# A change to a kernel

A Trainium2 kernel in raw Bass. Each change is traced through the code before it is run; then its result is given, and at the end why.

## The inputs

From the reference program:

~~~python
D_MODEL = 1024
BATCH = 1
SEQ = 256
DEPTH = 2
HEAD_DIM = 64
N_HEADS_SB = 8
N_HEADS_RET = 8
N_HEADS_SWA = 16
N_KV_SWA = 4
WINDOW = 128
Q_BLOCK = 128
RET_CHUNK = 128
ROPE_THETA = 10000.0
N_GROUPS = 4
EXPERTS_PER_GROUP = 8
N_EXPERTS = N_GROUPS * EXPERTS_PER_GROUP
TOP_K_IN_GROUP = 2
D_EXPERT = 512
MOE_BLOCK = 256
EPS = 1e-6
W_SB = N_HEADS_SB * HEAD_DIM
W_RET = N_HEADS_RET * HEAD_DIM
IN_AB = 3 * W_SB + 4 * W_RET
OUT_AB = W_SB + W_RET
W_Q_SWA = N_HEADS_SWA * HEAD_DIM
W_KV_SWA = N_KV_SWA * HEAD_DIM
IN_C = W_Q_SWA + 2 * W_KV_SWA
N_EVEN = (DEPTH + 1) // 2
N_ODD = DEPTH // 2
kernel_name = 'hybrid_sb_retnet_swa_hmoe'
_drawn_inputs = setup_inputs
def setup_inputs(seed: int = 0) -> dict:
    key = jax.random.key(seed)
    ks = jax.random.split(key, 20)
    f32 = jnp.float32
    nrm = lambda k, shape, fan_in: jax.random.normal(k, shape, f32) * (fan_in ** -0.5)
    return {
        'x': jax.random.normal(ks[0], (BATCH, SEQ, D_MODEL), f32),
        'attn_norm_g': 1.0 + 0.02 * jax.random.normal(ks[1], (DEPTH, D_MODEL), f32),
        'ffn_norm_g': 1.0 + 0.02 * jax.random.normal(ks[2], (DEPTH, D_MODEL), f32),
        'w_in_ab': nrm(ks[3], (N_EVEN, D_MODEL, IN_AB), D_MODEL),
        'w_out_ab': nrm(ks[4], (N_EVEN, OUT_AB, D_MODEL), OUT_AB),
        'ret_gn_g': 1.0 + 0.02 * jax.random.normal(ks[5], (N_EVEN, W_RET), f32),
        'w_in_c': nrm(ks[6], (N_ODD, D_MODEL, IN_C), D_MODEL),
        'b_in_c': 0.02 * jax.random.normal(ks[7], (N_ODD, IN_C), f32),
        'sinks': 0.5 * jax.random.normal(ks[8], (N_ODD, N_HEADS_SWA), f32),
        'w_out_c': nrm(ks[9], (N_ODD, W_Q_SWA, D_MODEL), W_Q_SWA),
        'b_out_c': 0.02 * jax.random.normal(ks[10], (N_ODD, D_MODEL), f32),
        'w_group': nrm(ks[11], (DEPTH, D_MODEL, N_GROUPS), D_MODEL),
        'w_expert_router': nrm(ks[12], (DEPTH, D_MODEL, N_EXPERTS), D_MODEL),
        'w_gate': nrm(ks[13], (DEPTH, N_EXPERTS, D_MODEL, D_EXPERT), D_MODEL),
        'w_up': nrm(ks[14], (DEPTH, N_EXPERTS, D_MODEL, D_EXPERT), D_MODEL),
        'w_down': nrm(ks[15], (DEPTH, N_EXPERTS, D_EXPERT, D_MODEL), D_EXPERT),
        'final_norm_g': 1.0 + 0.02 * jax.random.normal(ks[16], (D_MODEL,), f32),
    }
def setup_inputs(seed=0):
    import zlib
    import numpy as np
    out = dict(_drawn_inputs(seed))
    spreads = {}
    factors = {'sinks': 4.896, 'final_norm_g': 2.864}
    for name, (base, spread) in spreads.items():
        noise = np.random.default_rng([zlib.crc32(name.encode()), seed]).standard_normal(out[name].shape)
        drawn = base * np.exp(spread * noise) if base else spread * noise
        out[name] = __import__('jax').numpy.asarray(drawn.astype(out[name].dtype))
    for name, factor in factors.items():
        out[name] = (out[name] * factor).astype(out[name].dtype)
    return out
~~~

## The kernel

This version passes the check below. Parts that the changes do not touch are left out, as marked.

~~~python
from contextlib import ExitStack
import numpy as np
import concourse.bass as bass
from concourse import mybir
F32 = mybir.dt.float32
I32 = mybir.dt.int32
ALU = mybir.AluOpType
ACT = mybir.ActivationFunctionType
AX_X = mybir.AxisListType.X
P = 128
D = 1024
S = 256
NB = S // P
KD = D // P
HD = 64
HALF = 512
DEPTH = 2
# ... lines 18 to 25 left out
C_IN = 3
C_UNITS = C_IN + 2
C_COLS = [2 * HALF, 0, HALF]
C_CHUNKS = [0, 2, 4, 6, 1, 3, 5, 7]
EXPERTS = 32
GROUPS = 4
PER_GROUP = EXPERTS // GROUPS
DE = 512
MH = DE // P
CAP = 32
QUAD = P // CAP
PASSES = S // CAP
QUADS = EXPERTS // QUAD
QUAD_UNITS = 3 * QUAD
ROUTER = GROUPS + EXPERTS
RING = 7
LOOP = 8
# ... lines 43 to 50 stand in the diff
ARENA = STORE - RING * UNIT
EPS = 1e-6
# ... lines 53 to 57 left out
def by_chunk(rows):
    return rows.reshape(-1, P, KD).transpose(1, 0, 2).reshape(P, -1)
def chunk_columns(w):
# ... lines 61 to 68 stand in the diff
    f32 = np.float32
    p, c = np.arange(P)[:, None], np.arange(P)[None, :]
    before = (p < c).astype(f32)
# ... lines 72 to 90 left out
def hybrid_trunk(nc, b_in_c, sinks, w_gate, w_up, w_down, xT, w_ab, w_c, wo_ab, wo_c, gain_table, early_table,
                 late_table, decay_table, out):
    ctx = ExitStack()
    with ctx:
# ... lines 95 to 99 left out
        hT = sb("hT", [P, KD, S])
# ... lines 101 to 106 left out
        ones = sb("ones", [P, P])
# ... lines 108 to 120 left out
        def flat(v):
            return v.rearrange("p a b -> p (a b)")
        pos = [0]
        def carve(*shape, at=None):
            n = int(np.prod(shape))
            lo = pos[0] if at is None else at
# ... lines 127 to 175 left out
        e_h, e_hT = carve(DE), carve(MH, P)
        pick_wT = carve(S)
# ... lines 178 to 184 stand in the diff
        outT = squared
        spent = [0]
# ... lines 187 to 204 left out
        for table, parts in ((early, EARLY), (late, LATE)):
            lo = 0
# ... lines 207 to 209 left out
        ident, before, neg_from = spot["ident"], spot["before"], spot["neg_from"]
# ... lines 211 to 215 left out
        bank = [ctx.enter_context(nc.psum_tensor(f"bank{i}", [P, HALF], F32)) for i in range(8)]
# ... lines 217 to 221 left out
        ones_set = sem("ones_set")
        dve_step, act_step, pool_step = sem("dve_step"), sem("act_step"), sem("pool_step")
# ... lines 224 to 235 left out
        hr_turned = sem("hr_turned")
        hr_done = sem("hr_done")
        out_ready = sem("out_ready")
        out_done = sem("out_done")
        ab = {n: sem("ab_" + n) for n in (
            "used", "qk_evac", "act_evac", "rope_mul", "roped", "z", "log1p", "softplus", "cum", "expw",
            "weights", "av", "cat", "rq_turned", "rk_turned", "rq", "rk", "inner", "decayed", "ret_o", "oT", "ret_turned",
            "gn", "gn_centred", "gn_squared", "gn_var", "gn_root", "gn_turned", "gn_cat", "out")}
        w_landed = [sem(f"mixer_weights_landed{i}") for i in range(RING)]
# ... lines 245 to 247 left out
        parked = [sem(f"parked{i}") for i in range(PARKED)]
        once = {n: sem("routing_" + n) for n in (
            "logits", "gates", "group_less", "group_exp", "second", "second_exp",
            "chosen", "ranked", "fullest", "fullest_row", "rounds")}
        moe = []
        for l in range(DEPTH):
            m = {n: sem(f"m{l}_{n}") for n in (
                "down_low", "gathered", "xe", "xe_high", "silu", "hidden", "h_turned", "hT", "low_used",
                "low_landed", "pickT", "pickT_sb", "y_low", "y_high", "pick", "pick_w", "used", "combined")}
# ... lines 257 to 263 stand in the diff
        C_IN_BANKS = [[6, 7], [2, 3], [0, 1]]
        C_TURN_BANK, C_VALUE_BANK = 6, 7
        LOGIT_BANK, SUM_BANK, FULLEST_BANK = 6, 7, 5
# ... lines 267 to 271 left out
        def home(s):
            return ring[:, s, :] if s < RING else arena[:, spare(s - RING):spare(s - RING) + UNIT]
        def two_homes(s):
            return store[:, s * UNIT:(s + 2) * UNIT]
        def slot_in(s):
# ... lines 277 to 287 stand in the diff
            else:
# ... lines 289 to 296 stand in the diff
            return ring_place(i, j - j % 2)
        def row_bcast(v, n):
            return bass.AP(v.tensor, v.offset, [[0, P], [1, n]])
# ... lines 300 to 321 left out
        SCALED = SQUARES
        ACT_CHUNKS, DVE_CHUNKS = (0, 4, 1, 5), (2, 6, 3, 7)
# ... lines 324 to 330 stand in the diff
            off = (head % 2) * HD
            return t[off:off + HD, head // 2 if chunk is None else chunk, :]
# ... lines 333 to 393 stand in the diff
                return last
            for j, ks in enumerate(FIRST_CHUNKS):
                sp.dma_start(hT[:, ks, :], xT[:, ks, :]).then_inc(x_in[j], 16)
                sp.dma_start(slot_in(0)[:, ks, :], w_ab[0][:, ks, :]).then_inc((*first_in, w_landed[0])[j], 16)
            for u in range(1, AB_UNITS):
                s = u % RING
                if u >= RING:
                    sp.wait_ge(ab["used"], u - RING + 1)
                if u < AB_IN:
# ... lines 403 to 409 stand in the diff
            park(0, 0)
            sp.wait_ge(ab["decayed"], RET_HEADS)
            sp.wait_ge(ab["rk_turned"], 1)
            park(0, 1)
# ... lines 414 to 428 stand in the diff
                if u == 0:
                    for j, ks in enumerate(C_PIECES):
                        sp.dma_start(slot_in(c_slot(u))[:, ks, :], w_c[u][:, ks, :]).then_inc(
                            (*first_in, w_landed[AB_UNITS - RING])[j], 16)
                elif u < C_IN:
# ... lines 434 to 457 stand in the diff
                sp.dma_start(out_v[:, j:KD:4, :], outT[:, j:KD:4, :]).then_inc(out_done, 16)
            sp.wait_ge(out_done, 16 * (KD // 2))
        @block.gpsimd
        def _(pool):
            steps = [0]
            def link(op):
                steps[0] += 1
                op.then_inc(pool_step, 1)
                pool.wait_ge(pool_step, steps[0])
            link(pool.memset(minus_half[:], -0.5))
            pool.memset(ones[:], 1.0).then_inc(ones_set, 1)
# ... lines 469 to 534 left out
        def _(act):
            steps = [0]
# ... lines 537 to 609 left out
            for j in range(2):
                act.wait_ge(ab["ret_o"], 2 * j + 2)
                act.activation(flat(r_oT[:, 2 * j:2 * j + 2, :]), bank[4 + j][:], ACT.Copy).then_inc(ab["oT"], 1)
# ... lines 613 to 615 left out
            def experts(l):
# ... lines 617 to 621 left out
                act.activation(chunk_of(H_BANKS, KD - 1), hT[:, KD - 1, :], ACT.Copy).then_inc(h_put, 1)
                tokens_out(l)
                act.wait_ge(once["group_less"], l + 1)
                for b in range(NB):
                    op = act.activation(g_exp[:, b], g_less[:, b], ACT.Exp, scale=rstd[:, 2 * l + 1, b:b + 1])
                op.then_inc(once["group_exp"], 1)
                act.wait_ge(once["second"], l + 1)
                for b in range(NB):
# ... lines 630 to 636 stand in the diff
                def copy_hidden(i):
# ... lines 638 to 644 stand in the diff
                    act.activation(pick_wT, bank[7][:, 0:S], ACT.Copy).then_inc(m["pickT_sb"], 1)
                def take_first(part):
                    chunks, at = FIRST_GATHERS[part]
                    act.wait_ge(m["gathered"], part + 1)
# ... lines 649 to 658 stand in the diff
                act.wait_ge(once["rounds"], l + 1)
                last = act.value_load(rounds[0:1, l, 1:2], min_val=QUADS - 1, max_val=QUADS * PASSES - 1)
                n = act.value_load(rounds[0:1, l, 0:1], min_val=QUADS, max_val=QUADS * PASSES)
# ... lines 662 to 670 left out
                for pair in range(2):
                    op = act.activation(flat(last_wT[:, 2 * pair:2 * pair + 2, :]), bank[4 + pair][:], ACT.Copy)
                op.then_inc(m["pickT_sb"], 1)
# ... lines 674 to 680 stand in the diff
            def scale_out(n, k):
                act.activation(hg[:, k, :], chunk_of(H_BANKS, k), ACT.Copy, scale=gains[:, n, k:k + 1]).then_inc(scaled, 1)
            def square_out(k):
                act.activation(squared[:, k, :], chunk_of(H_BANKS, k), ACT.Square, scale=D ** -0.5).then_inc(squares, 1)
# ... lines 685 to 690 left out
            def turn_in(done, n, dst, banks, scale, signal):
# ... lines 692 to 694 left out
                op.then_inc(signal, 1)
# ... lines 696 to 739 left out
        def _(pe):
# ... lines 741 to 756 left out
            def project(dst, unit, steps=range(NB * KD), chunks=range(KD)):
                for step in steps:
                    b, k = divmod(step, KD)
                    op = pe.matmul(dst[b][:], hg[:, chunks[k], b * P:(b + 1) * P], unit[:, k, :],
                                   start=(k == 0), stop=(k == KD - 1))
                return op
# ... lines 763 to 768 stand in the diff
                s = u % RING
                if u > 0:
                    pe.wait_ge(w_landed[s], 16 * (u // RING + 1))
# ... lines 772 to 777 left out
                dst = bank[2 * (u % 2):2 * (u % 2) + 2]
# ... lines 779 to 794 left out
                op.then_inc(ab["used"], 1)
# ... lines 796 to 810 left out
            def stick_sums(g):
# ... lines 812 to 815 left out
                for s in range(2):
                    dst, t = bank[4 + 2 * (g % 2) + s], sb_w[:, 2 * (g % 2) + s, :]
                    for cols, src, m in (((0, S), (0, S), neg_from), ((P, S), (S, TRI), neg_ones[:]),
                                         ((S, TRI), (S, TRI), neg_from)):
                        op = pe.matmul(dst[:, cols[0]:cols[1]], m, t[:, src[0]:src[1]], start=False, stop=True,
                                       skip_group_check=True)
# ... lines 822 to 848 left out
            def turn_r(src):
                for c in range(4):
                    for b in range(NB):
                        lo = (c % 2) * S + b * P
# ... lines 853 to 873 left out
            def ret_values(pair):
# ... lines 875 to 877 left out
                for b, frm, to in ((0, slice(0, S), slice(0, S)), (1, slice(S, TRI), slice(P, S))):
                    for s in range(2):
                        head = 2 * pair + s
                        dst = bank[4 + pair // 2][s * HD:(s + 1) * HD, (pair % 2) * S:(pair % 2 + 1) * S]
# ... lines 882 to 884 left out
            def out_proj(l, t, unit, part, steps=range(32)):
                for step in steps:
                    k, c = divmod(step, 4)
                    op = pe.matmul(chunk_of(H_BANKS, k), unit[:, c, k * P:(k + 1) * P], t[:, 4 * part + c, :],
                                   start=(part == 0 and c == 0 and k < 4), stop=(part == 1 and c == 3),
                                   skip_group_check=True)
                return op
            def logits_of(l, k):
# ... lines 893 to 895 left out
                for b in range(NB):
                    lo = b * LOGIT_PITCH
                    op = pe.matmul(bank[LOGIT_BANK][:, lo:lo + ROUTER], hT[:, k, b * P:(b + 1) * P],
                                   router[:, l, k, :], start=(k == 0 and b == 0), stop=(k == KD - 1),
                                   skip_group_check=True)
                if k == KD - 1:
                    op.then_inc(once["logits"], 1)
            def turn_rows(l, high):
# ... lines 904 to 909 stand in the diff
                    op.then_inc(hr_turned, 1)
            def out_proj_high(l, t, unit, done, chunks=range(4)):
# ... lines 912 to 916 left out
                    if k > 0:
                        logits_of(l, k - 1)
# ... lines 919 to 925 stand in the diff
            for pair in range(4):
                if pair < 3:
# ... lines 928 to 945 left out
            out_proj(0, catT, slot_out(0), 0, range(28, 32)).then_inc(ab["used"], 1)
            pe.wait_ge(w_landed[(AB_IN + 1) % RING], 32)
            pe.wait_ge(ab["gn_cat"], 2)
            out_proj_high(0, catT, slot_out(1), ab["out"])
            def experts(l):
                m = moe[l]
                pe.wait_ge(once["chosen"], l + 1)
                one = chosen.rearrange("p b g e -> p (b g e)")
                ranked = bank[LOGIT_BANK][:, RANKS:RANKS + NB * EXPERTS]
# ... lines 955 to 960 stand in the diff
                        for k in range(4):
                            for b in range(NB):
                                op = pe.matmul(of_block(bank[4 + high], k), hr[:, b, 4 * high + k, :], pick[:, b, :],
                                               start=(b == 0), stop=(b == NB - 1))
                        op.then_inc(m["gathered"], 1)
                def gather_first(part):
                    chunks, at = FIRST_GATHERS[part]
                    if part == 0:
                        pe.wait_ge(m["pick"], 1)
                        pe.wait_ge(hr_done, 4 * l + 4)
                    for place, k in enumerate(chunks):
                        for b in range(NB):
                            op = pe.matmul(of_block(bank[at], place), hr[:, b, k, :], pick[:, b, :],
                                           start=(b == 0), stop=(b == NB - 1))
                    op.then_inc(m["gathered"], 1)
                def first_gates():
                    def gates(lo, hi, copied, count):
                        pe.wait_ge(m[copied], count)
                        return four(0, 0, bank[6], xeT, KD, slice(0, DE), part=(lo, hi))
# ... lines 980 to 1017 stand in the diff
                    for b in range(NB):
                        op = turn(of_block(bank[7], b), pick_w[:, b, :])
                    op.then_inc(m["pickT"], 1)
                def combine(i):
# ... lines 1022 to 1024 left out
                    for k in range(KD):
                        pe.matmul(chunk_of(H_BANKS, k), e_y[:, k, :], pick_wT, start=False, stop=False,
                                  skip_group_check=True)
                def last_down(e, t):
                    k, loads = landing((0, t), 2 * QUAD + e)
                    unit = slot_out(LOOP_SLOTS[l][ring_place((0, 0), 2 * QUAD + e)[0]])
                    if e == QUAD - 1:
                        pe.wait_ge(m["low_landed"], 16 * (t + EARLY_LOADS))
                    else:
                        pe.wait_ge(m["landed"][k], 16 * loads)
                    if e == 0:
                        pe.wait_ge(m["pickT_sb"], n)
                    else:
                        pe.wait_ge(m["y_low"], last + e)
                        pe.wait_ge(m["y_high"], last + e)
                    for steps in (range(0, MH // 2), range(MH // 2, MH)):
                        if e == QUAD - 1 and MH - 1 in steps:
                            pe.wait_ge(m["landed"][k], 16 * loads)
                        for j, signal in enumerate((m["down_low"], m["used"])):
# ... lines 1044 to 1048 left out
                            if MH - 1 in steps:
                                op.then_inc(signal, 1)
# ... lines 1051 to 1058 left out
                def last_combine(e):
                    for j, ready in enumerate((m["y_low"], m["y_high"])):
                        pe.wait_ge(ready, n + e)
# ... lines 1062 to 1067 left out
                def quad(i, place, first=False, second=False, final=False):
                    if not first:
                        turn_weights(i)
                    if final:
                        combine(i)
                        last_weights()
                        stay_busy(24, ident, ones[:])
                    if first:
                        first_gates()
# ... lines 1077 to 1092 stand in the diff
                    if first:
                        pe.wait_ge(once["rounds"], l + 1)
                    if not final:
# ... lines 1096 to 1104 left out
                    pe.wait_ge(m["hT"], i + 1)
                    if final:
                        for e in range(QUAD):
                            last_down(e, half)
# ... lines 1109 to 1115 stand in the diff
                quad(1, (0, 0), second=True)
                pe.wait_ge(once["rounds"], l + 1)
                n = pe.value_load(rounds[0:1, l, 0:1], min_val=QUADS, max_val=QUADS * PASSES)
                last = pe.value_load(rounds[0:1, l, 1:2], min_val=QUADS - 1, max_val=QUADS * PASSES - 1)
# ... lines 1120 to 1126 left out
            for b in range(NB):
                for i, k in enumerate(C_CHUNKS):
                    for j, ks in enumerate(C_PIECES):
                        if b == 0 and i == ks.start:
                            pe.wait_ge((*first_in, w_landed[AB_UNITS - RING])[j], 32)
# ... lines 1132 to 1139 left out
            op.then_inc(cc["used"], 1)
            pe.wait_ge(w_landed[AB_UNITS - RING + 1], 32)
# ... lines 1142 to 1147 left out
            def turn_q(j):
# ... lines 1149 to 1151 left out
                for c in range(4):
                    for b in range(NB):
                        lo = (c % 2) * S + b * P
# ... lines 1155 to 1182 left out
            def swa_values(pair):
                cols = slice(pair // 2 * HD, (pair // 2 + 1) * HD)
# ... lines 1185 to 1196 left out
            def out_chunk(pair, lo, hi):
                part, c = divmod(pair, 4)
# ... lines 1199 to 1258 left out
        def _(dve):
# ... lines 1260 to 1391 left out
            def experts(l):
# ... lines 1393 to 1414 left out
                dve.tensor_reduce(e_max2, e_rest, AX_X, ALU.max).then_inc(once["second"], 1)
                dve.wait_ge(once["second"], l + 1)
# ... lines 1417 to 1421 left out
                dve.tensor_tensor(chosen, e_both, spread(g_hot, PER_GROUP), ALU.mult).then_inc(once["chosen"], 1)
                dve.wait_ge(once["ranked"], l + 1)
# ... lines 1424 to 1435 left out
                def take_first(part):
                    chunks, at = FIRST_GATHERS[part]
                    dve.wait_ge(m["gathered"], part + 1)
                    dve.tensor_copy(flat(xeT[:, chunks[0]:chunks[-1] + 1, :]), bank[at][:, 0:P * len(chunks)]).then_inc(m["xe"], 1)
                one_hot(0, first=True)
                take_first(0)
# ... lines 1442 to 1447 stand in the diff
                dve.wait_ge(once["group_exp"], l + 1)
                link(dve.tensor_reduce(g_sum, g_exp, AX_X, ALU.add))
                dve.wait_ge(once["second_exp"], l + 1)
# ... lines 1451 to 1455 left out
                dve.tensor_tensor(e_gate1, e_hot1, spread(gate1, PER_GROUP), ALU.mult)
                link(dve.tensor_tensor(e_gate2, e_hot2, spread(gate2, PER_GROUP), ALU.mult))
# ... lines 1458 to 1473 stand in the diff
                    op = dve.tensor_scalar(more[0:1, j - 1:j], fullest_all[0:1], CAP * j + 0.5, float(QUADS),
                                           ALU.is_ge, ALU.mult)
# ... lines 1476 to 1480 left out
                dve.tensor_scalar(rounds[0:1, l, 3:4], fullest_all[0:1], 0.5, float(QUADS // 2 - 1),
                                  ALU.mult, ALU.add).then_inc(once["rounds"], 1)
# ... lines 1483 to 1485 left out
                dve.wait_ge(once["rounds"], l + 1)
                n = dve.value_load(rounds[0:1, l, 0:1], min_val=QUADS, max_val=QUADS * PASSES)
                last = dve.value_load(rounds[0:1, l, 1:2], min_val=QUADS - 1, max_val=QUADS * PASSES - 1)
# ... lines 1489 to 1617 left out
            for j in range(4):
                if j < 3:
                    dve.wait_ge(scaled, SCALED[4] + 2 * j + 2)
                else:
                    dve.wait_ge(dve_step, steps[0])
# ... lines 1623 to 1625 left out
def kernel(**inputs):
    import concourse.bacc as bacc
# ... lines 1628 to 1635 stand in the diff
    arrays["wo_ab"], arrays["wo_c"] = (chunk_columns(np.asarray(inputs[n])[0]) for n in ("w_out_ab", "w_out_c"))
    arrays["gain_table"], arrays["early_table"], arrays["late_table"], arrays["decay_table"] = tables(
# ... lines 1638 to 1643 left out
~~~

## The check

Each version is built for the chip and then run in the instruction-level simulator with its race detector on. The run must end, and the outputs must be finite and agree with the reference within bounds. A version can fail by a data race, a semaphore race, a deadlock, NaN or inf, wrong values, a read of memory that it has not written, or a refusal by the build. The simulator fills memory that was never written with NaN and refuses most reads of bytes that still belong to an earlier tile.

## Change 1, to the kernel above

~~~diff
--- before.py
+++ after.py
@@ -43,8 +43,9 @@
 PARKED = 3
 UNIT = 4096
 SPARE = 4
-PIECES = [slice(0, DE), slice(DE, 2 * DE), slice(2 * DE, 4 * DE), slice(4 * DE, UNIT)]
-EARLY_LOADS = 12
+HALF_UNIT = UNIT // 2
+EARLY_LOADS = 1
+PER_QUAD = 5
 LOGIT_PITCH = 64
 DESK = 2112
 STORE = RING * UNIT + SPARE * UNIT + DESK
@@ -61,8 +62,10 @@
     return np.ascontiguousarray(w.reshape(D, P, KD).transpose(0, 2, 1).reshape(D, D))
 def down_by_chunk(w):
     return np.ascontiguousarray(w.reshape(DEPTH, EXPERTS, DE, P, KD).swapaxes(3, 4).reshape(DEPTH, EXPERTS, DE, D))
-def by_pairs(w):
-    return np.ascontiguousarray(w.reshape(DEPTH, EXPERTS // 2, 2, P, UNIT).swapaxes(2, 3))
+def experts_aside(w):
+    return np.ascontiguousarray(w.reshape(DEPTH, QUADS, QUAD, P, UNIT).swapaxes(2, 3))
+def chunks_aside(w):
+    return np.ascontiguousarray(w.reshape(DEPTH, QUADS, QUAD, P, KD, DE).transpose(0, 1, 3, 4, 2, 5))
 def column_units(w, cols):
     return np.ascontiguousarray(np.stack([w[:, c:c + HALF].reshape(P, KD, HALF) for c in cols]))
 def tables(attn_norm_g, ffn_norm_g, final_norm_g, ret_gn_g, w_group, w_expert_router, b_out_c):
@@ -178,7 +181,7 @@
         assert pos[0] <= DESK_END
         e_y = hg[:].rearrange("p k n -> p (k n)")[:, 0:D].rearrange("p (k c) -> p k c", k=KD)
         xeT = hg[:].rearrange("p k n -> p (k n)")[:, D:D + KD * P].rearrange("p (k n) -> p k n", k=KD)
-        early_rows = [flat(hT[:])[:, 0:D], flat(hT[:])[:, D:2 * D], flat(e_y)]
+        early_rows = [flat(hT[:])[:, 0:D], flat(hT[:])[:, D:2 * D]]
         last_y = xeT.rearrange("p (e j) n -> p e j n", e=QUAD)
         last_wT = e_y.rearrange("p (e j) n -> p e (j n)", e=QUAD)
         squared = hr[:].rearrange("p b k c -> p (b k c)").rearrange("p (k n) -> p k n", k=KD)
@@ -257,7 +260,7 @@
             m["landed"] = [sem(f"m{l}_landed{i}") for i in range(LOOP)]
             moe.append(m)
         out_v = out.rearrange("(p k) n -> p k n", k=KD)
-        FIRST_CHUNKS = [slice(0, 1), slice(1, 4), slice(4, KD)]
+        FIRST_CHUNKS = [slice(0, 2), slice(2, 4), slice(4, KD)]
         wo_ab_v = wo_ab.rearrange("(u c p) n -> u p c n", u=2, p=P)
         wo_c_v = wo_c.rearrange("(u c p) n -> u p c n", u=2, p=P)
         H_BANKS = [0, 1, 2, 3]
@@ -277,11 +280,11 @@
             return as_in(home(s))
         def slot_out(s):
             return as_out(home(s))
-        LOOP_SLOTS = [[1, 2, 3, 4, 5, 6, RING + 3, 0], [RING + 3, 4, 5, 0, 1, 2, 3, 6]]
+        LOOP_SLOTS = [[3, 4, 5, 6, RING + 3, 0, 1, 2], [5, 0, 1, 6, RING + 3, 2, 3, 4]]
         PARK_SLOTS = [RING, RING + 1, RING + 2]
         FIRST_RING = QUAD_UNITS - PARKED
         def c_slot(u):
-            return (6, 0, 1, 2, 3)[u]
+            return (0, 1, 2, 3, 4)[u]
         def ring_place(i, j):
             if i == 0:
                 v, turns = (j if j < LOOP else j - PARKED), 0
@@ -289,8 +292,10 @@
                 which, t = i
                 v, turns = FIRST_RING + which * QUAD_UNITS + j, 3 * t
             return v % LOOP, v // LOOP + 1 + turns
+        def singly(i):
+            return i == 0 or isinstance(i[1], int) and i == (0, 0)
         def landing(i, j):
-            if i == 0 or isinstance(i[1], int) and i == (0, 0):
+            if singly(i):
                 return ring_place(i, j)
             if i[0] == 0 and j == QUAD_UNITS - 1:
                 return ring_place((0, 0), j)[0], i[1] + 3
@@ -324,7 +329,7 @@
         assert C_CHUNKS == [k for both in zip(ACT_CHUNKS, DVE_CHUNKS) for k in both]
         C_PIECES = [slice(0, 2), slice(2, 4), slice(4, KD)]
         ACT_LAST, DVE_LAST = (0, 4, 1, 5, 2, 6), (3, 7)
-        FIRST_GATHERS = [((0,), 4), ((1,), 5), ((2, 3), 7), ((4, 5), 4), ((6, 7), 5)]
+        FIRST_GATHERS = [((0,), 4), ((1,), 5), ((2,), 7), ((3,), 4), ((4, 5), 5), ((6, 7), 7)]
         def hr_bank(b, high):
             return bank[(7, 4)[b] if high else 4 + b]
         def head_rows(t, head, chunk=None):
@@ -333,61 +338,52 @@
         block = ctx.enter_context(nc.Block())
         @block.sync
         def _(sp):
-            def expert_flat(l, e, kind):
-                return (w_gate, w_up, w_down)[kind][l, e // 2, :, e % 2, :]
-            def expert_pair(l, pair, kind):
-                return (w_gate, w_up, w_down)[kind][l, bass.ds(pair, 1)].rearrange("a p t n -> p (a t n)")
-            def load(l, e, j, k):
-                sp.dma_start(home(LOOP_SLOTS[l][k]), expert_flat(l, e, j // QUAD)).then_inc(moe[l]["landed"][k], 16)
+            weights = (w_gate, w_up, w_down)
+            def units(l, quad, j, n=1):
+                kind, at = divmod(j, QUAD)
+                return weights[kind][l, quad][:, at * UNIT:(at + n) * UNIT]
+            def units_of(l, quad, j, n=1):
+                kind, at = divmod(j, QUAD)
+                return weights[kind][l, bass.ds(quad, 1)].rearrange("a p n -> p (a n)")[:, at * UNIT:(at + n) * UNIT]
+            def load(l, quad, j, k):
+                sp.dma_start(home(LOOP_SLOTS[l][k]), units(l, quad, j)).then_inc(moe[l]["landed"][k], 16)
             def first(l, j):
-                load(l, j % QUAD, j, ring_place(0, j)[0])
+                load(l, 0, j, ring_place(0, j)[0])
             def park(l, n):
-                sp.dma_start(home(PARK_SLOTS[n]), expert_flat(l, n, 2)).then_inc(parked[n], 16)
+                sp.dma_start(home(PARK_SLOTS[n]), units(l, 0, 2 * QUAD + n)).then_inc(parked[n], 16)
             def experts(l):
                 m = moe[l]
-                opening = [(QUAD - 1, QUAD_UNITS - 1)] + [(QUAD + j, j) for j in range(QUAD - 1)]
-                last_rows = expert_flat(l, QUAD - 1, 2)
+                last_rows = units(l, 0, QUAD_UNITS - 1)
                 sp.wait_ge(once["logits"], l + 1)
                 sp.wait_ge(h_put, KD * (l + 1))
-                sp.dma_start(flat(hT[:]), last_rows[:, 0:2 * D]).then_inc(m["low_landed"], 16)
-                sp.wait_ge(hr_turned, 4 * l + 2)
-                sp.dma_start(flat(e_y), last_rows[:, 2 * D:3 * D]).then_inc(m["low_landed"], 16)
-                for part, cols in enumerate(PIECES):
-                    if part < 3:
-                        sp.wait_ge(m["low_used"], part + 1)
-                    else:
-                        sp.wait_ge(m["used"], 1)
-                    for k, (e, j) in enumerate(opening):
-                        landed = m["low_landed"] if part < 3 else m["landed"][k]
-                        if k > 0:
-                            sp.dma_start(home(LOOP_SLOTS[l][k])[:, cols], expert_flat(l, e, j // QUAD)[:, cols]).then_inc(landed, 16)
-                        elif part == 0:
-                            sp.dma_start(home(LOOP_SLOTS[l][0])[:, cols], last_rows[:, 3 * D:3 * D + DE]).then_inc(landed, 16)
-                        elif part == 1:
-                            sp.dma_start(home(LOOP_SLOTS[l][0])[:, cols], last_rows[:, 3 * D + DE:UNIT]).then_inc(m["landed"][0], 16)
-                for j in range(QUAD - 1, QUAD_UNITS):
-                    if j in (3, 7, 8):
-                        sp.wait_ge(m["used"], {3: 2, 7: 3, 8: 4}[j])
-                    load(l, QUAD + j % QUAD, j, ring_place((0, 0), j)[0])
+                sp.dma_start(flat(hT[:]), last_rows[:, 0:HALF_UNIT]).then_inc(m["low_landed"], 16)
+                sp.wait_ge(m["low_used"], 1)
+                sp.dma_start(home(LOOP_SLOTS[l][0])[:, 0:HALF_UNIT], last_rows[:, HALF_UNIT:UNIT]).then_inc(m["landed"][0], 16)
+                for j in range(QUAD_UNITS):
+                    if j == 1:
+                        sp.wait_ge(m["low_used"], 2)
+                    elif j in (0, 2, 3, 5, 7, 8, 10):
+                        sp.wait_ge(m["used"], {0: 1, 2: 2, 3: 3, 5: 4, 7: 5, 8: 6, 10: 7}[j])
+                    load(l, 1, j, ring_place((0, 0), j)[0])
                 sp.wait_ge(once["rounds"], l + 1)
                 last = sp.value_load(rounds[0:1, l, 1:2], min_val=QUADS - 1, max_val=QUADS * PASSES - 1)
                 half = sp.value_load(rounds[0:1, l, 3:4], min_val=QUADS // 2 - 1, max_val=QUADS * PASSES // 2 - 1)
-                def last_unit(pair, k):
-                    for lo, landed in ((0, m["low_landed"]), (UNIT // 2, m["landed"][k])):
-                        sp.dma_start(home(LOOP_SLOTS[l][k])[:, lo:lo + UNIT // 2],
-                                     expert_pair(l, pair, 2)[:, UNIT + lo:UNIT + lo + UNIT // 2]).then_inc(landed, 16)
+                def last_units(quad, k):
+                    src = units_of(l, quad, QUAD_UNITS - 2, 2)
+                    sp.dma_start(home(LOOP_SLOTS[l][k]), src[:, 0:UNIT]).then_inc(m["landed"][k], 16)
+                    for lo, landed in ((0, m["low_landed"]), (HALF_UNIT, m["landed"][k + 1])):
+                        sp.dma_start(home(LOOP_SLOTS[l][k + 1])[:, lo:lo + HALF_UNIT],
+                                     src[:, UNIT + lo:UNIT + lo + HALF_UNIT]).then_inc(landed, 16)
                 def quad(i, which):
+                    sp.compute_val((i % QUADS) * (QUAD * D * DE) * 4)
                     for j in range(0, QUAD_UNITS, 2):
-                        pair = (i % QUADS) * (QUAD // 2) + j % QUAD // 2
-                        sp.compute_val(pair * (2 * D * DE) * 4)
-                        if j % QUAD == 0:
-                            sp.wait_ge(m["used"], 3 * i - 1 + j // QUAD)
+                        if j in (0, 2, 4, 8, 10):
+                            sp.wait_ge(m["used"], PER_QUAD * i + {0: -2, 2: -1, 4: 0, 8: 1, 10: 2}[j])
                         k = ring_place((which, 0), j)[0]
                         if which == 0 and j == QUAD_UNITS - 2:
-                            sp.dma_start(home(LOOP_SLOTS[l][k]), expert_pair(l, pair, 2)[:, 0:UNIT]).then_inc(m["landed"][k], 16)
-                            last_unit(pair, ring_place((which, 0), j + 1)[0])
+                            last_units(i % QUADS, k)
                         else:
-                            sp.dma_start(two_homes(LOOP_SLOTS[l][k]), expert_pair(l, pair, j // QUAD)).then_inc(m["landed"][k], 16)
+                            sp.dma_start(two_homes(LOOP_SLOTS[l][k]), units_of(l, i % QUADS, j, 2)).then_inc(m["landed"][k], 16)
                 with sp.Fori(1, half + 1) as t:
                     quad(2 * t, 1)
                     quad(2 * t + 1, 0)
@@ -403,7 +399,7 @@
                     sp.dma_start(slot_in(s), w_ab[u]).then_inc(w_landed[s], 16)
                 else:
                     sp.dma_start(slot_out(s), wo_ab_v[u - AB_IN]).then_inc(w_landed[s], 16)
-            for j, u in ((1, 2), (2, 3), (3, 4), (4, 5), (5, 6)):
+            for j, u in ((7, 2), (0, 3), (1, 4), (2, 5), (3, 6)):
                 sp.wait_ge(ab["used"], u + 1)
                 first(0, j)
             sp.wait_ge(ab["av"], 4)
@@ -414,15 +410,15 @@
             sp.wait_ge(ab["ret_o"], 4)
             park(0, 2)
             sp.wait_ge(ab["used"], AB_IN + 1)
-            first(0, 7)
+            first(0, 5)
             sp.wait_ge(ab["gn_turned"], NB)
+            first(0, 4)
+            sp.wait_ge(ab["out"], KD)
             first(0, 6)
-            sp.wait_ge(ab["out"], KD)
-            first(0, 0)
             last = experts(0)
             for u in range(C_UNITS):
-                if u in (0, C_IN, C_UNITS - 1):
-                    sp.wait_ge(moe[0]["used"], 3 * last + (2 if u == 0 else u))
+                if u in (0, 2, C_UNITS - 1):
+                    sp.wait_ge(moe[0]["used"], PER_QUAD * last + {0: 3, 2: 4, C_UNITS - 1: 5}[u])
                 if u == 1:
                     for dst, src, n in ((sinks_b[:], sinks, SWA_HEADS), (c_bin, b_in_c, C_IN * HALF)):
                         sp.dma_start(dst, row_bcast(src, n)).then_inc(rows_in, 16)
@@ -434,24 +430,24 @@
                     sp.dma_start(slot_in(c_slot(u)), w_c[u]).then_inc(w_landed[AB_UNITS - RING + u], 16)
                 else:
                     sp.dma_start(slot_out(c_slot(u)), wo_c_v[u - C_IN]).then_inc(w_landed[AB_UNITS - RING + u], 16)
-            sp.wait_ge(moe[0]["used"], 3 * last + 5)
-            first(1, 1)
-            sp.wait_ge(moe[0]["used"], 3 * last + 6)
-            first(1, 2)
-            for j, u in ((7, 0), (3, 1), (4, 2)):
+            sp.wait_ge(moe[0]["used"], PER_QUAD * last + 6)
+            first(1, 0)
+            sp.wait_ge(moe[0]["used"], PER_QUAD * last + 7)
+            first(1, 3)
+            for j, u in ((1, 0), (2, 1), (5, 2)):
                 sp.wait_ge(cc["used"], u + 1)
                 first(1, j)
             sp.wait_ge(cc["roped"], C_IN)
             park(1, 0)
             sp.wait_ge(cc["used"], C_UNITS - 1)
-            first(1, 5)
+            first(1, 6)
             sp.wait_ge(cc["scores"], SWA_HEADS)
             park(1, 1)
             sp.wait_ge(cc["p_turned"], SWA_HEADS)
             park(1, 2)
             sp.wait_ge(cc["out"], KD)
-            first(1, 0)
-            first(1, 6)
+            first(1, 4)
+            first(1, 7)
             experts(1)
             for j in range(KD // 2):
                 sp.wait_ge(out_ready, j + 1)
@@ -630,7 +626,7 @@
                     op = act.activation(e_ratio[:, b], e_max2[:, b], ACT.Exp, scale=rstd[:, 2 * l + 1, b:b + 1])
                 op.then_inc(once["second_exp"], 1)
                 def silu(i, first=False):
-                    act.wait_ge(m["used"], 3 * i + 1)
+                    act.wait_ge(m["used"], PER_QUAD * i + 2)
                     if not first:
                         act.wait_ge(m["hidden"], i)
                     act.activation(e_h, bank[6][:], ACT.Silu).then_inc(m["silu"], 1)
@@ -638,7 +634,7 @@
                     act.wait_ge(m["h_turned"], i + 1)
                     act.activation(flat(e_hT), bank[6][:], ACT.Copy).then_inc(m["hT"], 1)
                 def copy_high(i):
-                    act.wait_ge(m["used"], 3 * i)
+                    act.wait_ge(m["used"], PER_QUAD * i)
                     act.activation(flat(e_y[:, 4:8, :]), bank[5][:], ACT.Copy).then_inc(m["y_high"], 1)
                 def copy_weights(i):
                     act.wait_ge(m["pickT"], i)
@@ -649,10 +645,11 @@
                     act.activation(flat(xeT[:, chunks[0]:chunks[-1] + 1, :]), bank[at][:, 0:P * len(chunks)],
                                    ACT.Copy).then_inc(m["xe_high"], 1)
                 def take_high(i):
-                    act.wait_ge(m["gathered"], 2 * i + 5)
+                    act.wait_ge(m["gathered"], 2 * i + 6)
                     act.activation(flat(xeT[:, 4:8, :]), bank[5][:], ACT.Copy).then_inc(m["xe_high"], 1)
                 take_first(2)
                 take_first(4)
+                take_first(5)
                 silu(0, first=True)
                 take_high(1)
                 copy_hidden(0)
@@ -674,7 +671,7 @@
                 silu(last)
                 copy_hidden(last)
                 for e in range(QUAD):
-                    act.wait_ge(m["used"], 3 * last + 3 + e)
+                    act.wait_ge(m["used"], PER_QUAD * (last + 1) + e)
                     act.activation(last_y[:, e, 1, :], bank[5][:, 0:P], ACT.Copy).then_inc(m["y_high"], 1)
                 act.wait_ge(m["combined"], 1)
             experts(0)
@@ -763,6 +760,9 @@
             def stay_busy(n, lhsT, rhs):
                 for _ in range(n):
                     pe.matmul(bank[7][:, 0:rhs.shape[1]], lhsT, rhs, start=True, stop=True)
+            def stay_warm(n):
+                for _ in range(n):
+                    pe.matmul(bank[LOGIT_BANK][:, S:S + P], ident, ones[:], start=False, stop=True, skip_group_check=True)
             pe.wait_ge(ones_set, 1)
             stay_busy(6, ones[:], ones[:])
             def in_proj(u):
@@ -904,6 +904,8 @@
                 pe.wait_ge(scaled, SCALED[2 * l + 1] + 4 * high + 4)
                 for b in range(NB):
                     if high:
+                        if b:
+                            stay_warm(3)
                         pe.wait_ge((ms_out, hr_done)[b], (2 * l + 2, 4 * l + 1)[b])
                     for k in range(4):
                         op = turn(of_block(hr_bank(b, high), k), hg[:, 4 * high + k, b * P:(b + 1) * P])
@@ -919,7 +921,9 @@
                 logits_of(l, KD - 1)
                 turn_rows(l, 0)
                 mean_squares(2 * l + 1, bank[SUM_BANK])
+                stay_warm(1)
                 turn_rows(l, 1)
+                stay_warm(1)
             inner(0)
             pe.wait_ge(w_landed[AB_IN % RING], 32)
             out_proj(0, catT, slot_out(0), 0, range(8, 11))
@@ -955,6 +959,7 @@
                 pe.matmul(ranked, before, one, start=False, stop=False, skip_group_check=True)
                 pe.matmul(ranked[:, EXPERTS:NB * EXPERTS], ones[:], one[:, 0:EXPERTS], start=False, stop=True,
                           skip_group_check=True).then_inc(once["ranked"], 1)
+                stay_warm(3)
                 def gather(i):
                     pe.wait_ge(m["pick"], i + 1)
                     for high in range(2):
@@ -980,38 +985,54 @@
                     gather_first(0)
                     gather_first(1)
                     gates(0, 1, "xe", 1).then_inc(m["low_used"], 1)
-                    gates(1, 2, "xe", 2).then_inc(m["low_used"], 1)
                     gather_first(2)
                     gather_first(3)
-                    gates(2, 4, "xe_high", 1).then_inc(m["low_used"], 1)
+                    gates(1, 2, "xe", 2)
+                    gates(2, 3, "xe_high", 1)
+                    gates(3, 4, "xe", 3).then_inc(m["used"], 1)
                     gather_first(4)
-                    gates(4, 6, "xe", 3)
-                    gates(6, 8, "xe_high", 2).then_inc(m["used"], 1)
-                def four(place, kind, dst, lhsT, steps, cols, strips=range(QUAD), part=None):
+                    gather_first(5)
+                    gates(4, 6, "xe_high", 2).then_inc(m["low_used"], 1)
+                    gates(6, 8, "xe_high", 3).then_inc(m["used"], 1)
+                def four(place, kind, dst, lhsT, steps, cols, part=None):
+                    def slot(j):
+                        return LOOP_SLOTS[l][ring_place(place, j)[0]]
                     unit = {}
-                    for s in strips:
+                    for s in range(QUAD if kind == 2 else 0):
                         j = QUAD * kind + s
-                        view = slot_out if kind == 2 else slot_in
-                        if place == 0 and 0 <= j - 2 * QUAD < PARKED:
+                        if place == 0 and j - 2 * QUAD < PARKED:
                             pe.wait_ge(parked[j - 2 * QUAD], 16 * (l + 1))
-                            unit[s] = view(PARK_SLOTS[j - 2 * QUAD])
+                            unit[s] = slot_out(PARK_SLOTS[j - 2 * QUAD])
                         else:
                             k, loads = landing(place, j)
                             pe.wait_ge(m["landed"][k], 16 * loads)
-                            unit[s] = view(LOOP_SLOTS[l][ring_place(place, j)[0]])
+                            unit[s] = slot_out(slot(j))
                     if place == 0 and kind == 2:
                         pe.wait_ge(m["low_landed"], 16 * EARLY_LOADS)
                     if place != 0 and place[0] == 0 and kind == 2:
                         pe.wait_ge(m["low_landed"], 16 * (place[1] + EARLY_LOADS))
                     for q in range(*(part or (steps,))):
-                        for s in strips:
+                        c = QUAD * kind + q // 2
+                        if kind < 2 and q % 2 == 0 and (singly(place) or q % 4 == 0):
+                            k, loads = landing(place, c)
+                            pe.wait_ge(m["landed"][k], 16 * loads)
+                        for s in range(QUAD):
                             rows = slice(s * CAP, (s + 1) * CAP)
-                            moving = unit[s][:, q, cols]
-                            if place == 0 and kind == 2 and s == QUAD - 1:
-                                moving = (*early_rows, unit[s][:, 0, :])[q][:, cols]
+                            if kind < 2:
+                                at = (q % 2) * HALF_UNIT + s * DE
+                                moving = home(slot(c))[:, at:at + DE]
+                            elif place == 0 and s == QUAD - 1:
+                                moving = (*early_rows, unit[s][:, 0, :], unit[s][:, 1, :])[q][:, cols]
+                            else:
+                                moving = unit[s][:, q, cols]
                             op = pe.matmul(dst[rows, :], lhsT[:, q, rows], moving,
                                            start=(q == 0), stop=(q == steps - 1))
                     return op
+                def halves(place, kind, dst, ready=()):
+                    for high in range(2):
+                        for signal, count in ready[high:high + 1]:
+                            pe.wait_ge(signal, count)
+                        four(place, kind, dst, xeT, KD, slice(0, DE), part=(4 * high, 4 * high + 4)).then_inc(m["used"], 1)
                 def turn_weights(i):
                     pe.wait_ge(m["pick_w"], i)
                     pe.wait_ge(m["hidden"], i)
@@ -1077,16 +1098,10 @@
                         pe.wait_ge(once["fullest"], l + 1)
                         pe.transpose(bank[FULLEST_BANK][0:1, FULLEST:FULLEST + P], fullest, ident).then_inc(once["fullest_row"], 1)
                     else:
-                        pe.wait_ge(m["xe"], i + 3)
-                        pe.wait_ge(m["xe_high"], i + 2)
                         pe.wait_ge(m["hT"], i)
-                        four(place, 0, bank[6], xeT, KD, slice(0, DE)).then_inc(m["used"], 1)
+                        halves(place, 0, bank[6], ready=((m["xe"], i + 3), (m["xe_high"], i + 3)))
                         pe.wait_ge(m["pickT_sb"], i)
-                    if final:
-                        four(place, 1, bank[7], xeT, KD, slice(0, DE), strips=(0, 1))
-                        four(place, 1, bank[7], xeT, KD, slice(0, DE), strips=(2, 3)).then_inc(m["used"], 1)
-                    else:
-                        four(place, 1, bank[7], xeT, KD, slice(0, DE)).then_inc(m["used"], 1)
+                    halves(place, 1, bank[7])
                     if not first:
                         pe.wait_ge(m["y_low"], i)
                         pe.wait_ge(m["y_high"], i)
@@ -1109,7 +1124,7 @@
                             last_combine(e)
                         return
                     pe.wait_ge(m["xe"], i + 4)
-                    pe.wait_ge(m["xe_high"], i + 3)
+                    pe.wait_ge(m["xe_high"], i + 4)
                     four(place, 2, bank[4], e_hT, MH, slice(0, HALF)).then_inc(m["down_low"], 1)
                     four(place, 2, bank[5], e_hT, MH, slice(HALF, D)).then_inc(m["used"], 1)
                 quad(0, 0, first=True)
@@ -1442,6 +1457,7 @@
                 take_first(1)
                 link(dve.tensor_reduce(fullest_of, ranks, AX_X, ALU.max))
                 dve.tensor_reduce(fullest, fullest_of, AX_X, ALU.max).then_inc(once["fullest"], 1)
+                take_first(3)
                 for j in range(1, PASSES):
                     op = rank_of_pass(j)
                 link(op)
@@ -1458,16 +1474,15 @@
                 dve.tensor_tensor(gate_all[:], e_gate1.rearrange("p b g e -> p b (g e)"),
                                   e_gate2.rearrange("p b g e -> p b (g e)"), ALU.add).then_inc(once["gates"], 1)
                 def take_low(i):
-                    dve.wait_ge(m["gathered"], 2 * i + 4)
+                    dve.wait_ge(m["gathered"], 2 * i + 5)
                     dve.tensor_copy(flat(xeT[:, 0:4, :]), bank[4][:]).then_inc(m["xe"], 1)
                 def hidden(i):
                     dve.wait_ge(m["silu"], i + 1)
-                    dve.wait_ge(m["used"], 3 * i + 2)
+                    dve.wait_ge(m["used"], PER_QUAD * i + 4)
                     dve.tensor_tensor(e_h, e_h, bank[7][:], ALU.mult).then_inc(m["hidden"], 1)
                 def copy_low(i):
-                    dve.wait_ge(m["used"], 3 * i)
+                    dve.wait_ge(m["used"], PER_QUAD * i)
                     dve.tensor_copy(flat(e_y[:, 0:4, :]), bank[4][:]).then_inc(m["y_low"], 1)
-                take_first(3)
                 dve.wait_ge(once["fullest_row"], l + 1)
                 link(dve.tensor_reduce(fullest_all[0:1], bank[FULLEST_BANK][0:1, FULLEST:FULLEST + P], AX_X, ALU.max))
                 for j in range(1, PASSES):
@@ -1628,8 +1643,9 @@
     from concourse.bass_utils import run_bass_kernel_spmd
     nc = bacc.Bacc("TRN2", target_bir_lowering=False, num_devices=1, dynamic_dma_scratch_size=1024)
     arrays = {f"in_{name}": np.ascontiguousarray(inputs[name]) for name in _INS}
-    arrays["in_w_gate"], arrays["in_w_up"] = by_pairs(np.asarray(inputs["w_gate"])), by_pairs(np.asarray(inputs["w_up"]))
-    arrays["in_w_down"] = by_pairs(down_by_chunk(np.asarray(inputs["w_down"])))
+    for name in ("w_gate", "w_up"):
+        arrays["in_" + name] = chunks_aside(np.asarray(inputs[name])).reshape(DEPTH, QUADS, P, QUAD * UNIT)
+    arrays["in_w_down"] = experts_aside(down_by_chunk(np.asarray(inputs["w_down"]))).reshape(DEPTH, QUADS, P, QUAD * UNIT)
     arrays["xT"] = np.ascontiguousarray(np.asarray(inputs["x"])[0].T.reshape(P, KD, S))
     arrays["w_ab"] = column_units(np.asarray(inputs["w_in_ab"])[0], range(0, AB_IN * HALF, HALF))
     arrays["w_c"] = np.ascontiguousarray(column_units(np.asarray(inputs["w_in_c"])[0], C_COLS)[:, :, C_CHUNKS])
~~~

### Trace

1. The hunks in order:
- Constants: `PIECES` goes, `HALF_UNIT`=2048, `EARLY_LOADS` 12→1, `PER_QUAD`=5.
- Host layouts `experts_aside`, `chunks_aside`.
- `early_rows` drops `e_y`. `FIRST_CHUNKS` becomes 0-1, 2-3, 4-7.
- `LOOP_SLOTS`, `c_slot`, `singly`, `landing`.
- `FIRST_GATHERS` has six parts in banks 4,5,7,4,5,7.
- SP: all expert loads, with `landed`, `low_landed`, `low_used`, `used`; C loads and `first` orders.
- ACT: counts of `used` and `gathered`, `take_first(5)`.
- PE: `stay_warm` writes bank 6 columns 256:384; `first_gates`, `four`, `halves`, `quad`.
- DVE: `take_first(3)` earlier, counts. Host: array building.

2. Layout. `chunks_aside` gives [depth, quad, p, k, expert, DE]; one row is 8·4·512 = 16384 = `QUAD * UNIT`. Unit c holds chunks 2c and 2c+1, 2048 floats each. PE reads `at = (q % 2) * HALF_UNIT + s * DE` from `c = QUAD * kind + q // 2`. For q=5, s=3, kind 1: unit 6, columns 3584:4096, which is chunk 5 of expert 3. Down units stay whole per expert. The quad stride is 128·16384 = `QUAD * D * DE` elements, and the factor 4 in `compute_val` gives bytes. Data and views agree.

3. Are pairs adjacent for `two_homes`? The old pair k5,k6 of layer 0 was slots 6 and RING+3, so the passing code places slot 10 directly after slot 6. The leaders are k=5,7,1,3. The new layer 0 pairs are (0,1),(2,3),(4,5),(6,10); the layer 1 pairs are (2,3),(4,5),(0,1),(6,10). All are adjacent.

4. Prologue, layer 0: unit j sits at k=j, so slots are 3,4,5,6,10,0,1,2. `first` of 7,0,1,2,3 goes to slots 2..6 after `used` 3..7. j=5 goes to slot 0 after `AB_IN + 1`=8, the out unit that held it. j=4 goes to slot 10 after `gn_turned`, where slot 10 was loaded before. j=6 goes to slot 1 after `out` reaches KD. Each slot's reader is finished.

5. PE signals in quad 0: `low_used` 1 after q=0 and 2 after q=5; `used` 1 after q=3, 2 after q=7, 3 and 4 from the up halves, 5 from down. The second half of the last down unit goes over k0's columns 0:2048 after `low_used` 1; q=1 reads 2048:4096, so no overlap. It brings `landed[0]` to 32, and `landing(0, 11)` is k0, 2. The down rows come from two `early_rows` in `hT` and then rows 0 and 1 of the unit in k0, matching the two DMA halves.

6. Quad 1 loads: j=0 into k1 after `used` 1 (unit 1 ended at q=3). j=1 into k2 after `low_used` 2 (unit 2 is q=4,5). j=2 into k3 after 2. j=3,4 into k4,k5 after 3. j=5,6 into k6,k7 after 4. j=7 into k0 after 5. j=8,9 into k1,k2 after 6, quad 1's low gates. j=10,11 into k3,k4 after 7. Each awaited PE point needs only loads issued earlier in SP's order, so no cycle forms. `ring_place((0,0),j)` gives load 2 for j=0..6 and 3 afterwards; k0 has first, half, j=7, also 3.

7. Loop trip i=2, which=1: j=0 into k5,k6 after 5i-2=8, quad 1's low up, which used j'=4,5. j=2 waits 9 for j'=6,7. j=4 waits 10, covering down units 8..11, so j=6 needs no further wait. j=8 waits 11 and j=10 waits 12, over this quad's own gate pairs. Counts: k5 and k7 reach 3 with j=0 and j=2 and 4 with j=8 and j=10, k1 and k3 reach 4, as `ring_place` returns. For i=3, j=11 uses k4 with `i[1] + 3`=4, after three single loads. `low_landed` is 1+t, matching `EARLY_LOADS`. PE waits at q=0 and q=4 cover the two pair leaders. The closing trip is i=last and has the same form.

8. Handoff. The final quad gives `used` 5last+1..4, then one per `last_down`. C slots 0,1 hold j=4,5 and wait +3. Slots 2,3 hold j=6,7 and wait +4. Slot 4 holds j=8 and waits +5. Layer 1's j=0 goes to slot 5 after +6 and j=3 to slot 6 after +7, experts 1 and 2. Then slots 0,1,2 follow `cc["used"]` 1,2,3; slot 3 follows 4; slots 10 and 4 follow `cc["out"]`. All are released. The readers of `c_slot` in C are left out.

9. Gathers. DVE takes parts 0,1,3 (`xe` 1,2,3); ACT takes 2,4,5 (`xe_high` 1,2,3). Part 3 reuses bank 4 after PE waited `xe` 1; part 4 reuses bank 5 after `xe` 2; part 5 reuses bank 7 after `xe_high` 1. The fullest transpose in bank 5 follows `xe_high` 2. Six first gathers make `gathered` 6; `gather(1)` makes 7 and 8, as `take_low(1)` and `take_high(1)` await. Quad 1 wants 4 and 4, which are produced. DVE's earlier `take_first(3)` needs only gathers already ahead of its wait on PE.

10. Consumers: `silu` waits 5i+2, `hidden` 5i+4, the copies 5i, the final copy 5(last+1)+e. These equal gate end, up end, previous down end and each `last_down`.

11. `stay_warm`: are the bytes or bits of the logits hurt? With start=False the Trainium skill's PSUM page has no bits cleared; columns 256:384 lie past the logits at 0:36 and 64:100. They are overwritten or added onto and no printed line reads them. Gates later start each quadrant of bank 6 afresh. `RANKS` is left out; if ranks sit below 256, as the layout suggests, their bytes are disjoint.

12. Does it meet another engine in bank 6? `ranked` is raised by the matmul just before `stay_warm(3)`, and DVE then works on the ranks with nothing holding PE. The PSUM page says any two engines on one bank and quadrant collide even at disjoint columns, so this is a chip hazard if DVE's unprinted lines read the bank there. It stays open whether the check counts disjoint columns; the DVE reads are left out.

13. `FIRST_CHUNKS` still has three pieces and covers 0..7. Its waits on the compute engines are left out. `x_in[j]` and the weight piece use the same slices, so the DMA side is consistent.

14. Weighing: every slot, semaphore count and layout closes, and no cycle was found. The riskiest new overwrite is `last_rows` over unit 0, closed by `low_used` 1 after `gates(0, 1, ...)`. The remaining doubt is the bank 6 neighbour of `stay_warm`, ordered by no printed line but disjoint in bytes from the logits. The forecast is a pass, with a bank conflict as the main alternative.

Verdict before the run: it passes the check (chance of passing: 66 in 100).

### Result

The version failed with a data race.

~~~text
PsumBankConflict: PSUM bank conflict (core 0): PE WRITE(bank6) and the earlier DVE READ(bank6) both use PSUM bank 6, partitions 0-31, and nothing orders them: the earlier instruction is DVE instruction #100 and engine PE is only synchronized with DVE instructions through #96.
Prior Instruction I-4668 : DVE TensorTensor out=[dt.float32@tmp_set+94:[[784, 128], [1, 64]]] in=[dt.float32@bank6_set+4:[[512, 128], [64, 2], [1, 32]], dt.float32@tmp_set+38:[[784, 128], [1, 8], [0, 8]]] op=AluOpType.subtract  update:S[dve_step]++1
Current Instruction I-1571 :  PE Matmult out=[dt.float32@bank6_set+256:[[512, 128], [1, 128]]] in=[dt.float32@ones_set:[[128, 128], [1, 128]], dt.float32@early_set:[[640, 128], [1, 128]]] start_tensor_calc=False stop_tensor_calc=True tile_size=(128, 128) tile_position=(0, 0) 
~~~

## Trying a fix

PE's `Matmult` writes 128 columns of bank 6 from 256 with `early_set` and `ones`: this is `stay_warm`. DVE instruction #100 reads bank 6 at +4, two blocks of 32, pitch 64: the expert logits. `logits_of` raises `once["logits"]` before `turn_rows` and the `stay_warm` calls there, so DVE may be reading while PE, synchronized only through #96, writes. Disjoint columns do not help. The call that fired is likely one of those before `pe.wait_ge(once["chosen"], l + 1)`. Step 12 suspected only the call after `ranked`, which likely has the same slip. A repair needs a bank whose readers PE has waited for. In `turn_rows` that is the destination bank after its wait, and after `ranked` it is bank 5 behind `hr_done` 4l+4. The closing `stay_warm(1)` has no such bank and goes.

~~~diff
--- before.py
+++ after.py
@@ -761,7 +761,7 @@
                 for _ in range(n):
                     pe.matmul(bank[7][:, 0:rhs.shape[1]], lhsT, rhs, start=True, stop=True)
-            def stay_warm(n):
+            def stay_warm(n, dst):
                 for _ in range(n):
-                    pe.matmul(bank[LOGIT_BANK][:, S:S + P], ident, ones[:], start=False, stop=True, skip_group_check=True)
+                    pe.matmul(dst[:, 0:P], ident, ones[:], start=True, stop=True)
             pe.wait_ge(ones_set, 1)
             stay_busy(6, ones[:], ones[:])
@@ -905,7 +905,6 @@
                 for b in range(NB):
                     if high:
-                        if b:
-                            stay_warm(3)
                         pe.wait_ge((ms_out, hr_done)[b], (2 * l + 2, 4 * l + 1)[b])
+                        stay_warm((1, 3)[b], hr_bank(b, high))
                     for k in range(4):
                         op = turn(of_block(hr_bank(b, high), k), hg[:, 4 * high + k, b * P:(b + 1) * P])
@@ -922,7 +921,5 @@
                 turn_rows(l, 0)
                 mean_squares(2 * l + 1, bank[SUM_BANK])
-                stay_warm(1)
                 turn_rows(l, 1)
-                stay_warm(1)
             inner(0)
             pe.wait_ge(w_landed[AB_IN % RING], 32)
@@ -960,5 +957,6 @@
                 pe.matmul(ranked[:, EXPERTS:NB * EXPERTS], ones[:], one[:, 0:EXPERTS], start=False, stop=True,
                           skip_group_check=True).then_inc(once["ranked"], 1)
-                stay_warm(3)
+                pe.wait_ge(hr_done, 4 * l + 4)
+                stay_warm(3, bank[5])
                 def gather(i):
                     pe.wait_ge(m["pick"], i + 1)
~~~

Every filler now writes a bank that the following transposes or gathers overwrite, behind the wait that already guards those writes, so bank 6 is left to the logits and ranks. The added `hr_done` wait is the one `gather_first(0)` makes next, with nothing between on PE but the fillers, which signal nothing, and the `pick` wait, so it cannot close a cycle. What remains is a second fault hidden behind the first, in the reordered loads or the left-out readers; a pass is more likely. Chance of passing: 77 in 100.

The patched version passed the check.

The pass confirms that, with the fillers out of bank 6, no race is reported; no hunk was tested alone, and the patched version was not run on a chip. It cures the fault. The fillers in `turn_rows` now follow their waits instead of filling them, and one call is lost. "has no such bank" is too strong: behind `hr_done` 4l+4, bank 5 would serve there too. The DVE reads after `ranked` were a guess at left-out lines. That the waits free banks 7, 4 and 5 also rests on left-out lines: it is inferred from the kernel's own writes to those banks, which stand behind the same waits.

## Why change 1 failed

The rule that decides, in the message and the Trainium skill's PSUM page, is bank and quadrant, not columns: two engines' accesses to one bank and quadrant need an order between them. In the first kernel PE's next printed write to bank 6 after the logits was `ranked`, which stood behind `once["chosen"]`. On a chip the skill says an overlap raises `PSUM_COLLISION` and mostly corrupts the read; whether these two overlap in time is not run.

The trace in hindsight. Step 12 quoted the right rule but applied it only to the call after `ranked`. The three calls around and inside `turn_rows(l, 1)` were never placed against the DVE work that `once["logits"]` had just released. Step 11 tested the filler by bytes and bits alone ("lie past the logits", "no printed line reads them"), which a bank conflict ignores. The gap shows in the printed order: `logits_of(l, KD - 1)` with its increment, then `stay_warm(1)` with no printed wait on `once["second"]` or `once["chosen"]`.

Step 12 also left open whether disjoint columns count, though the check runs a race detector and the rule that the step quotes makes them collide. The site it did examine, after `ranked`, is likely a real fault too: nothing printed holds PE while DVE likely reads the ranks from bank 6. No run tested that site alone, and the patched version has that call in bank 5. Step 14 then weighed "disjoint in bytes" as reassurance. The slot and semaphore counts of steps 5 to 8 hold on recount.

To carry over. When a filler matmul is added to a PSUM bank, list every call site and find what orders it against each other engine's reads and writes of that bank in the same quadrants, those before it and those after it. Disjoint columns do not count.
